# A change to a kernel

A Trainium2 kernel in raw Bass. Each change is traced through the code before it is run; then its result is given, and at the end why.

## The inputs

From the reference program:

~~~python
D_MODEL = 1024
BATCH = 1
SEQ = 256
DEPTH = 1
A_HEADS = 4
A_HEAD_DIM = 128
IDX_HEADS = 8
IDX_DIM = 64
TOPK_MAX = 256
B_HEADS = 4
B_KEY_DIM = 128
B_VAL_DIM = 128
B_CHUNK = 64
C_HEADS = 4
C_Q_RANK = 384
C_KV_RANK = 256
C_NOPE = 128
C_ROPE = 64
C_V = 128
ROPE_THETA = 10000.0
REL_BUCKETS = 32
REL_MAX_DIST = 128
D_FF = -(-8 * D_MODEL // (3 * 256)) * 256
QBLOCK = 128
EPS = 1e-6
N_BRANCH = 3
NEG_BIG = -1e30
LB_FLOOR = 1e-30
A_WIDTH = A_HEADS * A_HEAD_DIM
B_WIDTH = B_HEADS * B_VAL_DIM
C_WIDTH = C_HEADS * C_V
IN_SPLITS = (A_HEADS * A_HEAD_DIM, A_HEAD_DIM, A_HEAD_DIM,
             IDX_HEADS * IDX_DIM, IDX_DIM, IDX_HEADS,
             B_HEADS * B_KEY_DIM, B_HEADS * B_KEY_DIM,
             B_HEADS * B_VAL_DIM, B_HEADS * B_VAL_DIM,
             C_Q_RANK, C_KV_RANK, C_ROPE,
             N_BRANCH * D_MODEL)
IN_COLS = sum(IN_SPLITS)
PLE_DIM = 256
HEAD_DIM = 64
FOX_HEADS = 8
SB_HEADS = 8
FOX_WIDTH = FOX_HEADS * HEAD_DIM
D_FF_2 = 2816
def setup_inputs(seed=0):
    out = dict(first_inputs(seed))
    for name, value in second_inputs(seed + 1).items():
        if name != "x":
            out[name + "_2"] = value
    return out
def setup_inputs(seed=0):
    import zlib
    import numpy as np
    out = dict(_drawn_inputs(seed))
    spreads = {}
    factors = {'mla_q_norm': 8.0,
     'mla_kv_norm': 8.0,
     'hgrn_out_norm': 8.0,
     'attn_norm': 3.34,
     'ffn_norm': 5.05,
     'final_norm': 2.706,
     'ffn1_norm_2': 2.786,
     'forget_bias_2': 45.888,
     'q_norm_2': 8.0,
     'k_norm_2': 8.0,
     'ffn2_norm_2': 3.329,
     'ple_norm_2': 54.144}
    for name, (base, spread) in spreads.items():
        noise = np.random.default_rng([zlib.crc32(name.encode()), seed]).standard_normal(out[name].shape)
        drawn = base * np.exp(spread * noise) if base else spread * noise
        out[name] = __import__('jax').numpy.asarray(drawn.astype(out[name].dtype))
    for name, factor in factors.items():
        out[name] = (out[name] * factor).astype(out[name].dtype)
    return out
~~~

## The kernel

This version passes the check below. Parts that the changes do not touch are left out, as marked.

~~~python
from contextlib import ExitStack
import numpy as np
import concourse.bass as bass
from concourse import mybir
F32 = mybir.dt.float32
F32R = mybir.dt.float32r
I32 = mybir.dt.int32
ACT = mybir.ActivationFunctionType
ALU = mybir.AluOpType
AX = mybir.AxisListType
P = 128
T = 256
NT = T // P
D = 1024
KD = D // P
FF = 2816
KF = FF // P
A_H, B_H, C_H = 4, 4, 4
IDX_H, IDX_D = 8, 64
TOPK = 64
CHUNK = 64
QR, KVR, NOPE, ROPE = 384, 256, 128, 64
FOX_H, HD = 8, 64
# ... lines 24 to 29 left out
SLOT = 4 * FVL
# ... lines 31 to 84 left out
def stream_plan():
    tiles, first = [], {}
    def add(name, n, cols, half):
        first[name] = len(tiles)
        tiles.extend((name, i, cols, half) for i in range(n))
# ... lines 90 to 117 left out
TILES, FIRST = stream_plan()
BLOCKS, ENDS = {}, {}
# ... lines 120 to 136 left out
    for name, count, end in plan:
        BLOCKS[name] = n
# ... lines 139 to 193 left out
    steps("norm1")
    phase("w_gu0", KF); phase("w_dn0", 16)
    steps("norm2")
# ... lines 197 to 219 left out
    steps("norm5")
# ... lines 221 to 238 left out
def build(nc, a, out_t):
    with ExitStack() as ctx:
        sems = {}
        def S(name):
            if name not in sems:
                sems[name] = ctx.enter_context(nc.semaphore(name))
            return sems[name]
# ... lines 246 to 256 left out
        whi = fixed("whi", (2, SLOT), F32R)
        wlo = fixed("wlo", (2, SLOT), F32R)
        tmp = fixed("tmp", (4, T))
# ... lines 260 to 264 left out
        xr = fixed("xr", (T,))
        ones_row = fixed("ones_row", (T,))
        base = top[0]
        def arena(name, off, shape, dt=F32):
            assert base + 4 * (off + int(np.prod(shape))) <= nc.sbuf_usable_end, name
            return at(name, shape, base + 4 * off, dt)
# ... lines 271 to 287 left out
        iq = arena("iq", 12288, (4, T))
# ... lines 289 to 299 left out
        up1 = arena("up1", 14336, (4, T))
        bf = arena("bf", 16656, (B_H, T))
        bq = arena("bq", 17680, (B_H, T))
        bg = arena("bg", 18704, (B_H, T))
        bi = arena("bi", 19728, (NT, B_H * P))
# ... lines 305 to 341 left out
        sq_sum = arena("sq_sum", 20480, (T,))
        sq_ring2 = arena("sq_ring2", 20736, (2, T))
        sq_sum2 = arena("sq_sum2", 21248, (T,))
        xr1 = arena("xr1", 21504, (T,))
        ms1 = arena("ms1", 6144, (KD, 2 * T), F32R)
# ... lines 347 to 353 stand in the diff
        fq, fk, sq_, sk_ = (qk2[:, 4 * i:4 * i + 4, :] for i in range(4))
        fv = arena("fv", 4096, (NT, FOX_H * HD))
        sv = arena("sv", 5120, (NT, FOX_H * HD))
        gates2 = arena("gates2", 6144, (16, T))
        osplit2 = [arena(f"osplit2_{n}", 10240 + 2048 * i, (4, 2 * T), F32R) for i, n in enumerate(("fox", "sb"))]
        mixed2 = arena("mixed2", 14336, (KD, T))
        up2 = arena("up2", 16384, (4, T))
# ... lines 361 to 383 left out
        acc = [ctx.enter_context(nc.psum_tensor(f"acc{i}", [P, 512], F32)) for i in range(4)]
        area_a = ctx.enter_context(nc.psum_tensor("area_a", [P, 4, T], F32))
        area_t = ctx.enter_context(nc.psum_tensor("area_t", [P, 4, T], F32))
# ... lines 387 to 395 left out
        def causal(tt, c0):
            return con[:, c0 + (P if tt == 0 else 0):c0 + T]
        def free_value(g):
            if g in DONE_AFTER:
                return "block_done", DONE_AFTER[g]
            return "part_done", PARTS.index(g) + 1
        def norm_of(step):
            return VEC[{"norm0": "attn_norm", "norm1": "ffn_norm", "norm4": "mix_norm", "norm5": "ffn2_norm",
                        "norm6": "ple_norm"}[step]]
        def late_gain(step, k):
            c = 96 if step == "norm2" else norm_of(step)
            return (st if step == "norm2" else vec)[:, c + k:c + k + 1]
        SUMMED = {"norm1": "out1", "norm2": "dn0", "norm4": "dn1", "norm5": "out2", "norm6": "dn2"}
        SUMMED_NORMS = list(SUMMED)
        SQUARED = {BLOCKS[b] + k: (SUMMED_NORMS.index(n), k) for n, b in SUMMED.items() for k in range(KD)}
        VALUE_NORMS = ["norm0", "norm4"]
        RESIDUAL_OF = {s: (SUMMED[s], BLOCKS[SUMMED[s]]) for s in LATE_NORMS}
        LATE_BLOCK = {b + k: (s, k) for s, (_, b) in RESIDUAL_OF.items() for k in range(KD)}
# ... lines 414 to 424 stand in the diff
        def _(sp):
            e = EARLY_CONST
            sp.dma_start(con[:, 0:e], a["consts"][:, 0:e]).then_inc(S("con_loaded"), 16)
            xT = a["xT"].rearrange("k p t -> p k t")
# ... lines 429 to 442 left out
            def load(src, slot, n, lo_needed):
                sp.wait_ge(S("w_lo"), lo_needed)
                sp.dma_start(raw[:, slot, 0:n], src).then_inc(S(f"w_loaded{slot}"), 16)
# ... lines 446 to 451 left out
            def place_bias(tt):
                sp.wait_ge(S("bias_staged"), tt + 1)
                ks, c0 = P * (tt + 1), P * tt
                for m in range(4):
                    sp.dma_start(bias[m::4, :, c0:c0 + ks], stage[tt][:, ks * m:ks * m + ks])\
                        .then_inc(S("bias_placed"), 16)
            done = set()
            for g, (name, i, n, _) in enumerate(TILES):
                if name[2:4] in ("gu", "dn"):
                    if name not in done:
                        done.add(name)
                        load_run(name, KF if "gu" in name else 16)
                    if name == "w_gu0" and i == KF - 1:
                        sp.wait_ge(S("block_freed"), BLOCKS["gu0"] + 1)
                        sp.dma_start(fb[:], a["forget_bias"].partition_broadcast(P)).then_inc(S("fb_loaded"), 16)
                    if name == "w_gu2" and i == KF - 1:
                        sp.wait_ge(S("block_freed"), BLOCKS["gu2"] + 1)
                        sp.dma_start(praw[:], a["pT"].rearrange("k p t -> p k t")).then_inc(S("p_loaded"), 16)
                    continue
# ... lines 471 to 479 left out
        def _(pe):
            def mm(out, w, m, start, stop):
                return nc.tensor.matmul(out, w, m, start=start, stop=stop, skip_group_check=True)
            def one_region(bank, hi, lo, h, first, last):
# ... lines 484 to 506 stand in the diff
                for k in range(n_k):
                    c = c0 + k * pitch
                    hi_t = h[:, k0 + k, P * tt:P * tt + P]
                    lo_t = h[:, k0 + k, T + P * tt:T + P * tt + P]
                    mm(out, hi_t, whi[:, slot, c:c + width], first and k == 0, False)
                    mm(out, hi_t, wlo[:, slot, c:c + width], False, False)
                    m = mm(out, lo_t, whi[:, slot, c:c + width], False, last and k == n_k - 1)
# ... lines 514 to 516 left out
            def first_tile(g, n):
# ... lines 518 to 520 left out
                src = (ms1 if TILES[g][0] == "w_out1" else ms2) if mixed else hs
                for k in range(KD):
                    if mixed:
                        pe.wait_ge(S("ms_lo"), MS_BEFORE[g] + k + 1)
                    else:
# ... lines 526 to 538 stand in the diff
                t = take_t(name)
                i = SUMMED_NORMS.index(name)
                pe.wait_ge(S("squares_added"), (KD - 2) * (i + 1))
                mm(t[:, 0, :], ones, sq_sum[:], True, False)
                pe.wait_ge(S("square"), KD * (i + 1))
                m = mm(t[:, 0, :], ones, sq_ring[:, (KD - 1) % 2, :], False, True)
                if name == "norm2":
                    pe.wait_ge(S("squares2_added"), KD - 2)
                    mm(t[:, 1, :], ones, sq_sum2[:], True, False)
                    pe.wait_ge(S("square2"), KD)
                    m = mm(t[:, 1, :], ones, sq_ring2[:, (KD - 1) % 2, :], False, True)
                m.then_inc(S("t_full"), 1)
            def bank_free(n):
                if n >= 4:
                    pe.wait_ge(S("block_freed"), n - 3)
            def mixer_split(name, branch):
                if (name, branch) == ("w_up1", 1):
                    pe.wait_ge(S("hgrn_split"), 1)
                else:
                    last = {"w_up1": ("dsa_o", None, "mla_o"), "w_up2": ("fox_o1", "sb_o1")}[name][branch]
                    pe.wait_ge(S("a_freed"), TURN_A[last] + 1)
            def tile(g):
                name, i, _, _ = TILES[g]
                slot = g % 2
                first_of = {"w_projT_a": (BLOCKS["kpe_ik"], 2), "w_projT_b": (BLOCKS["projT_b"], 2),
                            "w_projT_c": (BLOCKS["bq"], 2), "w_projT_d": (BLOCKS["bg"], 2),
                            "w_gates1a": (BLOCKS["gates1a"], 2),
                            "w_gates1b": (BLOCKS["gates1b"], 2), "w_out1": (BLOCKS["out1"], 2),
                            "w_qk2": (BLOCKS["qk2"], 2), "w_gates2": (BLOCKS["gates2"], 2),
                            "w_out2": (BLOCKS["out2"], 2), "w_pg": (BLOCKS["pgp"], 2)}
# ... lines 569 to 572 left out
                elif name in first_of:
                    n0, per = first_of[name]
                    for b in range(per):
                        n = n0 + per * i + b
                        bank_free(n)
                        half_ready(g, b)
                        src = {"w_out1": ms1, "w_out2": ms2}.get(name, hs)
                        block_t(slot, b * KD * P, KD, n, src).then_inc(S("block_done"), 1)
                elif name in ("w_up1", "w_up2"):
                    n0, src = (BLOCKS["up1"], osplit) if name == "w_up1" else (BLOCKS["up2"], osplit2)
                    if i % 2 == 0:
                        mixer_split(name, i // 2)
                    for b in range(4):
# ... lines 586 to 588 left out
                        block_t(slot, b * 4 * P, 4, n, src[i // 2]).then_inc(S("block_done"), 1)
                elif name == "w_avw":
                    n0 = BLOCKS["avw"]
                    bank_free(n0 + 1)
                    for half in range(2):
                        half_ready(g, half)
                        for tt in range(NT):
                            m = block_n(slot, half * 4 * AVW, AVW, AVW, 4, n0 + tt, hs, tt, 4 * half,
                                        half == 0, half == 1)
                            if half:
                                m.then_inc(S("block_done"), 1)
                elif name in ("w_bi", "w_sv"):
                    n0 = BLOCKS[name[2:]]
                    if i == 0:
                        bank_free(n0 + 1)
                    for half in range(2):
                        half_ready(g, half)
                        for tt in range(NT):
                            m = block_n(slot, half * 1024, 512, 512, 2, n0 + tt, hs, tt, 4 * i + 2 * half,
                                        i == 0 and half == 0, i == 1 and half == 1)
                            if half and i:
                                m.then_inc(S("block_done"), 1)
                    if i == 0:
                        m.then_inc(S("part_done"), 1)
                elif name == "w_fvl":
                    n0 = BLOCKS["fvl"]
# ... lines 615 to 626 left out
                    else:
                        m.then_inc(S("block_done"), 4)
                elif name == "w_qb":
                    if i == 0:
                        pe.wait_ge(S("mla_split"), 1)
                    for b in range(3):
# ... lines 633 to 635 left out
                        block_t(slot, b * 3 * P, 3, n, cqs).then_inc(S("block_done"), 1)
                elif name == "w_kvb":
                    for b in range(4):
                        n = BLOCKS["kv_c"] + b
                        bank_free(n)
                        half_ready(g, 0)
                        block_t(slot, b * 2 * P, 2, n, ckvs).then_inc(S("block_done"), 1)
                    half_ready(g, 1)
                    for tt in range(NT):
                        n = BLOCKS["kv_c"] + 4 + tt
                        bank_free(n)
                        block_n(slot, 1024, 512, 512, 2, n, ckvs, tt).then_inc(S("block_done"), 1)
                elif name == "w_pp":
                    pe.wait_ge(S("p_split"), 2)
                    for b in range(KD):
                        n = BLOCKS["pgp"] + 8 + b
                        bank_free(n)
                        half_ready(g, b // 4)
                        block_t(slot, b * 2 * P, 2, n, ps).then_inc(S("block_done"), 1)
                else:
                    raise AssertionError(name)
            def gate_up(f):
                g0, n0 = FIRST[f"w_gu{f}"], BLOCKS[f"gu{f}"]
                first_tile(g0, n0)
                square_sums(("norm1", "norm2", "norm5")[f])
                for b in range(2):
                    bank_free(n0 + 2 + b)
                    half_ready(g0 + 1, b)
                    block_t((g0 + 1) % 2, b * KD * P, KD, n0 + 2 + b, hs).then_inc(S("block_done"), 1)
                with pe.Fori(1, KF // 2) as i:
                    for j in range(2):
                        for b in range(2):
                            pe.wait_ge(S("block_freed"), i * 4 + (n0 + 2 * j + b - 3))
                            pe.wait_ge(S("w_lo"), i * 4 + (2 * (g0 + j) + b + 1))
                            block_t((g0 + j) % 2, b * KD * P, KD, n0 + 2 * j + b, hs).then_inc(S("block_done"), 1)
            def down(f):
                g0, n0 = FIRST[f"w_dn{f}"], BLOCKS[f"dn{f}"]
                half = KF // 2
                with pe.Fori(0, 2) as i:
                    for o in range(4):
                        n, g = n0 + o, g0 + 2 * o
                        pe.wait_ge(S("block_freed"), i * 4 + (n - 3))
# ... lines 678 to 686 stand in the diff
            def take(step):
                if step in TURN_A and TURN_A[step]:
                    pe.wait_ge(S("a_freed"), TURN_A[step])
                return area_a
            def take_t(step):
# ... lines 692 to 695 left out
            def attend(step, pt0, pt1, value, turned, per_pair):
                pe.wait_ge(S("t_freed"), TURN_T[turned] + 1)
                o = take(step)
                for j in range(4):
                    h = j if step == "dsa_o" else HEAD_OF_SLOT[j]
                    if per_pair is None:
# ... lines 702 to 704 left out
                    mm(dst, value(0, h), pt0[:, j, :], True, False)
                    m = mm(dst[:, P:T], value(1, h), pt1[:, j, :], False, True)
# ... lines 707 to 715 left out
            def level(step):
# ... lines 717 to 719 left out
                for h in range(B_H):
                    for tt in range(NT):
                        at_ = slice(T * h + P * tt, T * h + P * tt + P)
                        if lv == 0:
                            w, m_ = hk[:, at_], flat(bq)[:, at_]
# ... lines 725 to 728 left out
            def bias_sums(i):
# ... lines 730 to 735 left out
                for piece in range(4):
                    if i < 2:
                        c, bank = 4 * i + piece, 0
                    else:
                        c, bank = 2 * (i - 2) + piece // 2, piece % 2
# ... lines 741 to 745 left out
            def step(name):
# ... lines 747 to 789 left out
                elif name == "rope_k":
                    have(BLOCKS["kpe_ik"])
                    o = take(name)
                    mm(o[:, 0, :], swap, kpe[:], True, True).then_inc(S("a_full"), 1)
# ... lines 794 to 837 left out
                elif name in ("norm_fq", "norm_fk"):
                    pe.wait_ge(S("head_squares"), 1)
                    t = flat(take_t(name))
                    first = 0 if name == "norm_fq" else 4 * T
# ... lines 842 to 845 left out
                elif name == "forget":
# ... lines 847 to 851 left out
                    mm(t[0:FOX_H, 0, P:T], flog[:, 1, :], tri[:, 0:P], False, True).then_inc(S("t_full"), 1)
# ... lines 853 to 896 left out
        SUM_DEST = {}
# ... lines 898 to 915 left out
        RESIDUAL = {BLOCKS[b] + k: (k, 1.0 if b in ("out1", "dn0") or b == "out2" else 0.5)
# ... lines 917 to 921 left out
        def _(act):
            def fn(out, in_, f, **kw):
                return nc.scalar.activation(out, in_, f, **kw)
            def link(ins):
                link.n += 1
                ins.then_inc(S("act_step"), 1)
                act.wait_ge(S("act_step"), link.n)
            link.n = 0
            flat = lambda v: v.rearrange("p a b -> p (a b)")
            def split_high(g, half):
# ... lines 932 to 940 left out
                fn(whi[:, g % 2, c], raw[:, g % 2, c], ACT.Copy).then_inc(S("w_hi"), 1)
            def square(n):
                i, k = SQUARED[n]
                act.wait_ge(S("block_freed"), n + 1)
# ... lines 945 to 949 left out
                if SUMMED_NORMS[i] == "norm2":
# ... lines 951 to 955 left out
            def residual_used(n):
                if n in LATE_BLOCK:
                    name, k = LATE_BLOCK[n]
                    act.wait_ge(S("block_freed"), n + 1)
                    fn(hs[:, k, 0:T], x[:, k, :], ACT.Copy, scale=late_gain(name, k)).then_inc(S("hs_hi"), 1)
                square(n)
            def mean_root(name):
                act.wait_ge(S("t_full"), TURN_T[name] + 1)
                if name == "norm2":
                    fn(xr1[:], area_t[:, 0, :], ACT.Sqrt, scale=1.0 / D, bias=epsb[:, 0:1])\
                        .then_inc(S("first_root"), 1)
                    act.wait_ge(S("means_joined"), 1)
                    fn(xr[:], xr[:], ACT.Sqrt, scale=1.0 / D).then_inc(S("t_freed"), 1)
                else:
                    fn(xr[:], area_t[:, 0, :], ACT.Sqrt, scale=1.0 / D, bias=epsb[:, 0:1]).then_inc(S("t_freed"), 1)
            def tile(g):
                split_high(g + 1, 0)
                split_high(g + 1, 1)
                if g == FIRST["w_pg"]:
                    mean_root("norm6")
                blocks = ENDING.get(g, [])
# ... lines 977 to 988 stand in the diff
            def gate_up(f):
                g0, n0 = FIRST[f"w_gu{f}"], BLOCKS[f"gu{f}"]
                def split_next(t, j, half):
                    if isinstance(t, int):
                        split_high(g0 + t + 1, half)
                        return
                    c = slice(half * KD * P, (half + 1) * KD * P)
# ... lines 996 to 1024 stand in the diff
                    body(i * 2 + 2, 0)
                    body(i * 2 + 3, 1)
                body(KF, 0, last=True)
            def down(f):
                for g in range(FIRST[f"w_dn{f}"], FIRST[f"w_dn{f}"] + 16):
                    tile(g)
            def hs_high(value_sem, value_base, src):
                for k in range(KD):
                    act.wait_ge(S(value_sem), value_base + k + 1)
                    fn(hs[:, k, 0:T], src(k), ACT.Copy).then_inc(S("hs_hi"), 1)
            def mixed_high(i, chunks):
                for k in chunks:
                    act.wait_ge(S("mixed"), (16, 24 + 8)[i - 1] + k + 1)
                    fn((ms1, ms2)[i - 1][:, k, 0:T], (mixed1, mixed2)[i - 1][:, k, :], ACT.Copy)\
                        .then_inc(S("ms_hi"), 1)
            def norm(name):
# ... lines 1041 to 1051 left out
                fn(xr[:], area_t[:, 0, :], ACT.Sqrt, scale=1.0 / D, bias=epsb[:, 0:1]).then_inc(S("t_freed"), 1)
                hs_high("h_value", KD * VALUE_NORMS.index(name), lambda k: tmp[:, k % 4, :])
# ... lines 1054 to 1067 left out
            def out_high(step, dst):
                act.wait_ge(S("a_full"), TURN_A[step] + 1)
                n = dst.shape[1]
                fn(dst, area_a[:, 0:n, :], ACT.Copy).then_inc(S("mix_hi"), 1)
# ... lines 1072 to 1077 left out
            def step(name):
# ... lines 1079 to 1097 left out
                elif name == "input_squares":
                    act.wait_ge(S("block_freed"), BLOCKS["projT_b"] + 10)
# ... lines 1100 to 1108 left out
                elif name == "mla_normed":
                    act.wait_ge(S("mla_value"), 1)
                    fn(cqs[:, :, 0:T], nval[:, 0:3, :], ACT.Copy)
                    fn(ckvs[:, :, 0:T], nval[:, 3:5, :], ACT.Copy).then_inc(S("mla_hi"), 1)
# ... lines 1113 to 1126 left out
                elif name in ("bias1", "bias5"):
                    act.wait_ge(S("t_full"), TURN_T[name] + 1)
                    out = stage[0 if name == "bias1" else 1]
                    fn(out[:], flat(area_t)[:, 0:out.shape[1]], ACT.Copy).then_inc(S("bias_staged"), 1)
# ... lines 1131 to 1139 left out
                elif name == "decay_xa":
                    act.wait_ge(S("block_freed"), BLOCKS["projT_b"] + 14)
# ... lines 1142 to 1156 left out
                elif name == "hgrn_n":
                    act.wait_ge(S("t_full"), TURN_T[name] + 1)
                    rms_factor(hx[1][:], flat(area_t), P, "t_freed")
                    act.wait_ge(S("block_freed"), BLOCKS["bg"] + 4)
                    fn(hx[0][:], flat(bg[:, :, :]), ACT.Silu).then_inc(S("hgrn_gate"), 1)
# ... lines 1162 to 1167 left out
                elif name.startswith("gate_sigmoid"):
                    first_block, b = name[12] == "1", int(name[14])
                    before = BLOCKS["gates2"] if not first_block else BLOCKS["gates1b"] - KD
                    act.wait_ge(S("block_freed"), before + (b + 1) * KD)
# ... lines 1172 to 1177 left out
                elif name == "head_squares":
                    act.wait_ge(S("block_freed"), BLOCKS["qk2"] + 8)
# ... lines 1180 to 1190 left out
                elif name == "log_forget":
                    act.wait_ge(S("block_freed"), BLOCKS["fvl"] + 4)
# ... lines 1193 to 1201 left out
                elif name.startswith("sb_s"):
# ... lines 1203 to 1205 left out
                    ks = keys(tt)
                    fn(s_z[:, :, 0:ks], area_a[:, :, 0:ks], ACT.Copy, scale=HD ** -0.5)
                    fn(s_a[:, :, 0:ks], area_a[:, :, 0:ks], ACT.Abs, scale=HD ** -0.5).then_inc(S("a_freed"), 1)
                    act.wait_ge(S("a_freed"), TURN_A[name] + 1)
                    link(fn(s_a[:, :, 0:ks], s_a[:, :, 0:ks], ACT.Exp, scale=-1.0))
                    fn(s_a[:, :, 0:ks], s_a[:, :, 0:ks], ACT.Ln, bias=1.0).then_inc(S("sb_log"), 1)
                elif name.startswith("sb_x"):
                    hg, tt = int(name[-2]), int(name[-1])
                    ks = keys(tt)
                    act.wait_ge(S("sb_arg"), 2 * hg + tt + 1)
                    fn(s_z[:, :, 0:ks], s_z[:, :, 0:ks], ACT.Exp).then_inc(S("sb_probs"), 1)
# ... lines 1217 to 1223 left out
                elif name == "split_p":
                    act.wait_ge(S("p_loaded"), 16)
                    fn(ps[:, :, 0:T], praw[:, :, :], ACT.Copy).then_inc(S("p_hi"), 1)
# ... lines 1227 to 1239 left out
        def _(dve):
            v = nc.vector
            flat = lambda w: w.rearrange("p a b -> p (a b)")
            def link(ins):
                link.n += 1
                ins.then_inc(S("dve_step"), 1)
                dve.wait_ge(S("dve_step"), link.n)
            link.n = 0
            def split_low(g, half):
                if g >= len(TILES):
                    return
                _, _, n, mid = TILES[g]
                dve.wait_ge(S("w_hi"), 2 * g + half + 1)
# ... lines 1253 to 1288 stand in the diff
                        late_low(n - 1)
                elif n in GATED:
                    u = GATED[n]
                    if KD + 4 <= u < 24 or u >= 24 + KD + 4:
                        dve.wait_ge(S("mixed"), u - 3)
                    dve.wait_ge(S("gates_on"), u // KD + 1)
                    g = gates[:, u, :] if u < 24 else gates2[:, u - 24, :]
                    v.tensor_tensor(SUM_DEST[n], bank[:, 0:T], g, ALU.mult).then_inc(S("block_freed"), 1)
                elif n in SUM_DEST and n < BLOCKS["pgp"] + 8:
                    v.tensor_tensor(SUM_DEST[n], bank[:, 0:T], xr[:], ALU.mult).then_inc(S("block_freed"), 1)
                elif n in SUM_DEST:
                    k = n - BLOCKS["pgp"] - 8
                    dve.wait_ge(S("ple_gate"), 1)
                    v.tensor_tensor(pp[:, k % 2, :], bank[:, 0:T], pg[:, k, :], ALU.mult)\
                        .then_inc(S("block_freed"), 1)
                    dve.wait_ge(S("block_freed"), n + 1)
                    v.tensor_tensor(x[:, k, :], x[:, k, :], pp[:, k % 2, :], ALU.add).then_inc(S("out_ready"), 1)
                elif n - BLOCKS["avw"] in (0, 1):
                    tt = n - BLOCKS["avw"]
                    v.tensor_copy(av[:, tt, :], bank[:, 0:P])
                    v.tensor_copy(iw[:, tt, :], bank[:, P:AVW]).then_inc(S("block_freed"), 1)
                elif n - BLOCKS["fvl"] in (2, 3):
                    dve.wait_ge(S("fb_loaded"), 16)
                    v.tensor_tensor(flog[:, n - BLOCKS["fvl"] - 2, :], bank[:, 0:FOX_H], fb[:], ALU.add)\
                        .then_inc(S("block_freed"), 1)
                else:
                    for name, buf, first in (("bi", bi, 0), ("kv_c", vc, 4), ("fvl", fv, 0), ("sv", sv, 0)):
                        if n - BLOCKS[name] - first in (0, 1):
                            v.tensor_copy(buf[:, n - BLOCKS[name] - first, :], bank[:, :])\
                                .then_inc(S("block_freed"), 1)
# ... lines 1319 to 1321 left out
            def tile(g):
                split_low(g + 1, 0)
                split_low(g + 1, 1)
                if g == FIRST["w_pg"]:
                    mean_factor("norm6")
                for n in ENDING.get(g, []):
# ... lines 1328 to 1334 stand in the diff
                        return
                    c = slice(half * KD * P, (half + 1) * KD * P)
# ... lines 1337 to 1362 stand in the diff
                    if not first:
# ... lines 1364 to 1380 stand in the diff
                for g in range(FIRST[f"w_dn{f}"], FIRST[f"w_dn{f}"] + 16):
                    tile(g)
            HS_ORDER = ("norm0", "norm1", "norm2", "norm4", "norm5", "norm6")
            def hs_low(name, k, src):
                dve.wait_ge(S("hs_hi"), KD * HS_ORDER.index(name) + k + 1)
                v.tensor_tensor(hs[:, k, T:2 * T], src, hs[:, k, 0:T].bitcast(F32), ALU.subtract)\
# ... lines 1387 to 1398 left out
            def mean_factor(name):
                if name == "norm2":
                    dve.wait_ge(S("t_full"), TURN_T[name] + 1)
                    dve.wait_ge(S("first_root"), 1)
                    link(v.tensor_tensor(xr[:], xr1[:], xr1[:], ALU.mult))
                    v.scalar_tensor_tensor(xr[:], xr[:], EPS * D, area_t[:, 1, :], ALU.mult, ALU.add)\
                        .then_inc(S("means_joined"), 1)
                dve.wait_ge(S("t_freed"), TURN_T[name] + 1)
                link(v.reciprocal(xr[:], xr[:]))
            def norm(name):
# ... lines 1409 to 1411 left out
                mean_factor(name)
                g = norm_of(name)
                for k in range(KD):
                    if k >= 2:
                        hs_low(name, k - 2, tmp[:, (k - 2) % 4, :])
                    v.scalar_tensor_tensor(tmp[:, k % 4, :], x[:, k, :], vec[:, g + k:g + k + 1], xr[:],
                                           ALU.mult, ALU.mult).then_inc(S("h_value"), 1)
                for k in (KD - 2, KD - 1):
                    hs_low(name, k, tmp[:, k % 4, :])
# ... lines 1421 to 1429 left out
            def bucket_mask(i):
# ... lines 1431 to 1435 left out
                ks, n = keys(tt), 2048 // keys(tt)
# ... lines 1437 to 1441 left out
            def bucket_steps():
# ... lines 1443 to 1449 left out
                hi, lo = (z[:, 28:156].rearrange("p (g c) -> p g c", c=32)[:, :, 0:A_H] for z in (zhi, zlo))
                link(v.tensor_copy(hi, zval[:, :, :]))
                v.tensor_tensor(lo, zval[:, :, :], hi.bitcast(F32), ALU.subtract).then_inc(S("drel_split"), 1)
            def top(part, tt):
                ks = keys(tt)
                sc, wk = score[:, 0:ks], work[:, 0:ks]
                best = st[:, 80:88]
                if part == "a":
                    dve.wait_ge(S("a_freed"), TURN_A[f"idx{tt}1"] + 1)
                    dve.wait_ge(S("block_freed"), BLOCKS["avw"] + 2)
# ... lines 1460 to 1492 left out
            def exponents(lv):
# ... lines 1494 to 1508 left out
                else:
                    b4 = hb[:].rearrange("p (h c j) -> p h c j", h=B_H, j=CHUNK)
                    e4 = e.rearrange("p (h c j) -> p h c j", h=B_H, j=CHUNK)
                    for c in range(2):
                        last = b4[:, :, c, CHUNK - 1:CHUNK].to_broadcast([P, B_H, CHUNK])
# ... lines 1514 to 1528 left out
            def step(name):
# ... lines 1530 to 1541 left out
                elif name.startswith("dsa_s"):
                    tt = int(name[5])
                    ks = keys(tt)
# ... lines 1545 to 1559 left out
                elif name == "mla_normed":
                    dve.wait_ge(S("t_freed"), TURN_T["mla_norm"] + 1)
                    for k in range(5):
                        src = cq[:, k, :] if k < 3 else ckv[:, k - 3, :]
# ... lines 1564 to 1576 left out
                elif name.startswith("mla_s"):
                    tt = int(name[5])
                    ks = keys(tt)
# ... lines 1580 to 1600 left out
                elif name == "level_m0":
# ... lines 1602 to 1606 left out
                    dve.wait_ge(S("block_freed"), BLOCKS["bq"] + 4)
# ... lines 1608 to 1614 left out
                elif name.startswith("lev") and not name.startswith("level"):
# ... lines 1616 to 1620 left out
                    src = (area_a if in_a else area_t)[:, :, :].rearrange("p h (t n) -> p (h t) n", n=P)
# ... lines 1622 to 1650 left out
                elif name == "log_forget":
                    dve.wait_ge(S("forget_log"), 1)
                    dve.wait_ge(S("block_freed"), BLOCKS["fvl"] + 4)
# ... lines 1654 to 1659 left out
                elif name.startswith("fox_s"):
                    hg, tt = int(name[-2]), int(name[-1])
                    ks = keys(tt)
# ... lines 1663 to 1683 left out
            def tables():
# ... lines 1685 to 1689 left out
                src = ang
                for c in two_pi:
                    link(v.scalar_tensor_tensor(rest[:], turns[:], -c, src[:], ALU.mult, ALU.add))
                    src = rest
# ... lines 1694 to 1734 left out
            def stick_breaking(name):
                hg, tt = int(name[-2]), int(name[-1])
                ks, n = keys(tt), 2 * hg + tt + 1
# ... lines 1738 to 1769 left out
        def _(pool):
            def gated_sums(up, mixed, block0, blocks, mixed_before):
                for u in range(blocks):
                    branch, k = u // KD, u % KD
                    pool.wait_ge(S("block_freed"), block0 + u + 1)
# ... lines 1775 to 1815 left out
def kernel(**inputs):
# ... lines 1817 to 1821 left out
    aq, ak, av, iq, ik, iw, bq, bf, bi, bg, cq, ckv, kpe, gl = np.split(w, np.cumsum(sizes)[:-1].tolist(), axis=1)
# ... lines 1823 to 1867 left out
    fq, fk, fv, fl, sq, sk, sv, gf, gs = np.split(w, np.cumsum(sizes)[:-1].tolist(), axis=1)
# ... lines 1869 to 1889 left out
~~~

## The check

Each version is built for the chip and then run in the instruction-level simulator with its race detector on. The run must end, and the outputs must be finite and agree with the reference within bounds. A version can fail by a data race, a semaphore race, a deadlock, NaN or inf, wrong values, a read of memory that it has not written, or a refusal by the build. The simulator fills memory that was never written with NaN and refuses most reads of bytes that still belong to an earlier tile.

## Change 1, to the kernel above

~~~diff
--- before.py
+++ after.py
@@ -347,7 +347,6 @@
         ms2 = arena("ms2", 0, (KD, 2 * T), F32R)
         hid = arena("hid", 0, (KF, 2 * T), F32R)
         gbuf = arena("gbuf", 11264, (2, T))
-        ubuf = arena("ubuf", 11776, (2, T))
         sbuf = arena("sbuf", 12288, (2, T))
         hbuf = arena("hbuf", 12800, (2, T))
         qk2 = arena("qk2", 0, (16, T))
@@ -414,11 +413,8 @@
         HS_BEFORE = {FIRST[n]: KD * i for i, n in enumerate(
             ("w_projT_a", "w_gu0", "w_gu1", "w_fvl", "w_gu2", "w_pg"))}
         MS_BEFORE = {FIRST[n]: KD * i for i, n in enumerate(("w_out1", "w_out2"))}
-        ONE = {BLOCKS[b] + k for b, c in (("kpe_ik", 2), ("iq", 4), ("projT_b", 14), ("bq", 4), ("bg", 4),
-                                         ("gates1a", 8), ("q_c", 6), ("kv_c", 4), ("gates1b", 16), ("up1", 24),
-                                         ("out1", 8), ("qk2", 16), ("gates2", 16), ("up2", 16), ("out2", 8),
-                                         ("pgp", 16)) for k in range(c)}
-        ONE |= {BLOCKS[b] + k for b in ("dn0", "dn1", "dn2") for k in (3, 7)}
+        TOKEN_MAJOR = {BLOCKS[b] + k for b, ks in (("avw", (0, 1)), ("bi", (0, 1)), ("kv_c", (4, 5)),
+                                                   ("fvl", (0, 1, 2, 3)), ("sv", (0, 1))) for k in ks}
         GATED = {BLOCKS[b] + k: u + k for b, c, u in (("up1", 24, 0), ("up2", 16, 24)) for k in range(c)}
         block = ctx.enter_context(nc.Block())
         @block.sync
@@ -484,23 +480,11 @@
                 mm(bank[:, 0:T], hi, h[:, 0:T], first, False)
                 mm(bank[:, 0:T], hi, h[:, T:2 * T], False, False)
                 return mm(bank[:, 0:T], lo, h[:, 0:T], False, last)
-            def block_t(slot, c0, n_k, n, h, k0=0, first=True, last=True, one=None):
-                bank = acc[n % 4]
+            def block_t(slot, c0, n_k, n, h, k0=0, first=True, last=True):
                 for k in range(n_k):
                     c = c0 + k * P
-                    if n in ONE if one is None else one:
-                        m = one_region(bank, whi[:, slot, c:c + P], wlo[:, slot, c:c + P], h[:, k0 + k, :],
-                                       first and k == 0, last and k == n_k - 1)
-                        continue
-                    hi = (bank[:, :], whi[:, slot, c:c + P], h[:, k0 + k, :])
-                    lo = (bank[:, 0:T], wlo[:, slot, c:c + P], h[:, k0 + k, 0:T])
-                    begin, end = first and k == 0, last and k == n_k - 1
-                    if end:
-                        mm(*lo, False, False)
-                        m = mm(*hi, begin, True)
-                    else:
-                        mm(*hi, begin, False)
-                        m = mm(*lo, False, False)
+                    m = one_region(acc[n % 4], whi[:, slot, c:c + P], wlo[:, slot, c:c + P], h[:, k0 + k, :],
+                                   first and k == 0, last and k == n_k - 1)
                 return m
             def block_n(slot, c0, pitch, width, n_k, n, h, tt, k0=0, first=True, last=True):
                 out = acc[n % 4][:, 0:width]
@@ -526,13 +510,8 @@
                         pe.wait_ge(S("hs_lo"), HS_BEFORE[g] + k + 1)
                     for b in range(2):
                         c = (b * KD + k) * P
-                        if n in ONE:
-                            m = one_region(acc[(n + b) % 4], whi[:, g % 2, c:c + P], wlo[:, g % 2, c:c + P],
-                                           src[:, k, :], k == 0, k == KD - 1)
-                        else:
-                            mm(acc[(n + b) % 4][:, :], whi[:, g % 2, c:c + P], src[:, k, :], k == 0, False)
-                            m = mm(acc[(n + b) % 4][:, 0:T], wlo[:, g % 2, c:c + P], src[:, k, 0:T], False,
-                                   k == KD - 1)
+                        m = one_region(acc[(n + b) % 4], whi[:, g % 2, c:c + P], wlo[:, g % 2, c:c + P],
+                                       src[:, k, :], k == 0, k == KD - 1)
                         if k == KD - 1:
                             m.then_inc(S("block_done"), 1)
             def square_sums(name):
@@ -678,9 +657,9 @@
                         for part in range(2):
                             pe.wait_ge(S("hid_lo"), KF * f + half * (part + 1))
                             pe.wait_ge(S("w_lo"), i * 16 + (2 * (g + part) + 1))
-                            block_t((g + part) % 2, 0, 6, n, hid, half * part, part == 0, False, o == 3)
+                            block_t((g + part) % 2, 0, 6, n, hid, half * part, part == 0, False)
                             pe.wait_ge(S("w_lo"), i * 16 + (2 * (g + part) + 2))
-                            m = block_t((g + part) % 2, 6 * P, 5, n, hid, half * part + 6, False, part == 1, o == 3)
+                            m = block_t((g + part) % 2, 6 * P, 5, n, hid, half * part + 6, False, part == 1)
                             m.then_inc(S("block_done" if part else "part_done"), 1)
             def have(*blocks):
                 pe.wait_ge(S("block_freed"), max(blocks) + 1)
@@ -977,12 +956,9 @@
                 for n in blocks:
                     if n in SQUARED and SQUARED[n][1]:
                         residual_used(n - 1)
-                    if n in ONE and n in SUM_DEST and n not in GATED and n < BLOCKS["pgp"]:
+                    if n in SUM_DEST and n not in GATED and n < BLOCKS["pgp"]:
                         act.wait_ge(S("block_done"), n + 1)
-                        fn(SUM_DEST[n], acc[n % 4][:, 0:T], ACT.Copy).then_inc(S("half_copied"), 1)
-                    elif n not in ONE and (n in SUM_DEST or n in RESIDUAL):
-                        act.wait_ge(S("block_done"), n + 1)
-                        fn(tmp[:, n % 4, :], acc[n % 4][:, T:2 * T], ACT.Copy).then_inc(S("half_copied"), 1)
+                        fn(SUM_DEST[n], acc[n % 4][:, 0:T], ACT.Copy).then_inc(S("copied"), 1)
                 if g == FIRST["w_pg"] + 3:
                     act.wait_ge(S("block_freed"), BLOCKS["pgp"] + 8)
                     fn(flat(pg[:, :, :]), flat(pg[:, :, :]), ACT.Sigmoid).then_inc(S("ple_gate"), 1)
@@ -996,29 +972,20 @@
                     if half == 0:
                         act.wait_ge(S(f"w_loaded{1 - j}"), (t - j) * 8 + (16 * ((g0 + j + 1) // 2) + 16))
                     fn(whi[:, 1 - j, c], raw[:, 1 - j, c], ACT.Copy).then_inc(S("w_hi"), 1)
-                def copy_half(t, j, b):
-                    k = (n0 + 2 * j + b) % 4
-                    act.wait_ge(S("block_done"), t * 2 + (n0 + b + 1))
-                    fn(tmp[:, k, :], acc[k][:, T:2 * T], ACT.Copy).then_inc(S("half_copied"), 1)
                 def body(t, j, first=False, second=False, last=False):
+                    if second:
+                        mean_root(("norm1", "norm2", "norm5")[f])
+                        split_next(t, j, 0)
+                        split_next(t, j, 1)
                     if not first:
-                        if second:
-                            copy_half(0, 0, 1)
-                            mean_root(("norm1", "norm2", "norm5")[f])
-                            split_next(t, j, 0)
-                            split_next(t, j, 1)
-                        act.wait_ge(S("gate_scaled"), t + KF * f)
+                        act.wait_ge(S("block_freed"), t * 2 + (n0 - 1))
                         fn(sbuf[:, 1 - j, :], gbuf[:, 1 - j, :], ACT.Silu).then_inc(S("silu"), 1)
-                        if not second:
-                            copy_half(t - 1, 1 - j, 1)
                     if not last and not second:
                         split_next(t, j, 0)
                         split_next(t, j, 1)
                     if not first:
-                        act.wait_ge(S("hid_value"), t + KF * f)
+                        act.wait_ge(S("block_freed"), t * 2 + n0)
                         fn(hid[:, t - 1, 0:T], hbuf[:, 1 - j, :], ACT.Copy).then_inc(S("hid_hi"), 1)
-                    if not last:
-                        copy_half(t, j, 0)
                 body(0, 0, first=True)
                 body(1, 1, second=True)
                 with act.Fori(0, KF // 2 - 1) as i:
@@ -1253,36 +1220,27 @@
                 c = slice(0, mid) if half == 0 else slice(mid, n)
                 v.tensor_tensor(wlo[:, g % 2, c], raw[:, g % 2, c], whi[:, g % 2, c].bitcast(F32), ALU.subtract)\
                     .then_inc(S("w_lo"), 1)
-            halves = [0]
+            copies = [0]
             def read_block(n):
-                if n in ONE and n in SUM_DEST and n not in GATED and n < BLOCKS["pgp"]:
-                    halves[0] += 1
-                    dve.wait_ge(S("half_copied"), halves[0])
+                if n in SUM_DEST and n not in GATED and n < BLOCKS["pgp"]:
+                    copies[0] += 1
+                    dve.wait_ge(S("copied"), copies[0])
                     dve.sem_inc(S("block_freed"), 1)
                     return
                 if 0 <= n - BLOCKS["dn1"] < KD:
                     k = n - BLOCKS["dn1"]
                     g = VEC["final_norm"] + k
                     link(v.scalar_tensor_tensor(x[:, k, :], x[:, k, :], vec[:, g:g + 1], xr1[:], ALU.mult, ALU.mult))
-                if n not in ONE and (n in SUM_DEST or n in RESIDUAL):
-                    halves[0] += 1
-                    dve.wait_ge(S("half_copied"), halves[0])
-                    bank, t = acc[n % 4][:, 0:T], tmp[:, n % 4, :]
-                else:
-                    dve.wait_ge(S("block_done"), n + 1)
-                    bank, t = acc[n % 4], None
+                dve.wait_ge(S("block_done"), n + 1)
+                bank = acc[n % 4]
                 if n in RESIDUAL:
                     k, scale = RESIDUAL[n]
                     if n in LATE_BLOCK and LATE_BLOCK[n][0] in ("norm1", "norm5"):
                         v.scalar_tensor_tensor(x[:, k, :], bank[:, 0:T], scale, x[:, k, :], ALU.mult, ALU.add)\
                             .then_inc(S("block_freed"), 1)
                     else:
-                        if t is None:
-                            t = tmp[:, n % 4, :]
-                            link(v.tensor_tensor(t, bank[:, 0:T], xr[:], ALU.mult))
-                        else:
-                            link(v.tensor_tensor(t, t, bank, ALU.add))
-                            link(v.tensor_tensor(t, t, xr[:], ALU.mult))
+                        t = tmp[:, n % 4, :]
+                        link(v.tensor_tensor(t, bank[:, 0:T], xr[:], ALU.mult))
                         v.scalar_tensor_tensor(x[:, k, :], t, scale, x[:, k, :], ALU.mult, ALU.add)\
                             .then_inc(S("block_freed"), 1)
                     if n in LATE_BLOCK and k:
@@ -1328,7 +1286,6 @@
                     read_block(n)
             def gate_up(f):
                 g0, n0 = FIRST[f"w_gu{f}"], BLOCKS[f"gu{f}"]
-                c0 = halves[0]
                 def split_next(t, j, half):
                     if isinstance(t, int):
                         split_low(g0 + t + 1, half)
@@ -1337,26 +1294,23 @@
                     dve.wait_ge(S("w_hi"), t * 2 + (2 * g0 + half + 3))
                     v.tensor_tensor(wlo[:, 1 - j, c], raw[:, 1 - j, c], whi[:, 1 - j, c].bitcast(F32),
                                     ALU.subtract).then_inc(S("w_lo"), 1)
-                def sum_halves(t, j, b):
-                    k = (n0 + 2 * j + b) % 4
-                    dve.wait_ge(S("half_copied"), t * 2 + (c0 + b + 1))
-                    v.tensor_tensor((gbuf, ubuf)[b][:, j, :], acc[k][:, 0:T], tmp[:, k, :], ALU.add)\
+                def gate(t, j):
+                    dve.wait_ge(S("block_done"), t * 2 + (n0 + 1))
+                    v.tensor_tensor(gbuf[:, j, :], acc[(n0 + 2 * j) % 4][:, 0:T], xr[:], ALU.mult)\
                         .then_inc(S("block_freed"), 1)
-                def scale_gate(t, j):
-                    dve.wait_ge(S("block_freed"), t * 2 + (n0 + 1))
-                    v.tensor_tensor(gbuf[:, j, :], gbuf[:, j, :], xr[:], ALU.mult).then_inc(S("gate_scaled"), 1)
+                def gated(t, j):
+                    dve.wait_ge(S("block_done"), t * 2 + (n0 + 2))
+                    dve.wait_ge(S("silu"), t + (KF * f + 1))
+                    v.tensor_tensor(hbuf[:, j, :], acc[(n0 + 2 * j + 1) % 4][:, 0:T], sbuf[:, j, :], ALU.mult)\
+                        .then_inc(S("block_freed"), 1)
                 def body(t, j, first=False, second=False, last=False):
+                    if second:
+                        mean_factor(("norm1", "norm2", "norm5")[f])
+                        gate(0, 0)
+                        split_next(t, j, 0)
+                        split_next(t, j, 1)
                     if not first:
-                        sum_halves(t - 1, 1 - j, 1)
-                        if second:
-                            mean_factor(("norm1", "norm2", "norm5")[f])
-                            scale_gate(0, 0)
-                            split_next(t, j, 0)
-                            split_next(t, j, 1)
-                        dve.wait_ge(S("silu"), t + KF * f)
-                        dve.wait_ge(S("block_freed"), t * 2 + n0)
-                        v.tensor_tensor(hbuf[:, 1 - j, :], sbuf[:, 1 - j, :], ubuf[:, 1 - j, :], ALU.mult)\
-                            .then_inc(S("hid_value"), 1)
+                        gated(t - 1, 1 - j)
                     if not last and not second:
                         split_next(t, j, 0)
                         split_next(t, j, 1)
@@ -1364,17 +1318,14 @@
                         dve.wait_ge(S("hid_hi"), t + KF * f)
                         v.tensor_tensor(hid[:, t - 1, T:2 * T], hbuf[:, 1 - j, :], hid[:, t - 1, 0:T].bitcast(F32),
                                         ALU.subtract).then_inc(S("hid_lo"), 1)
-                    if not last:
-                        sum_halves(t, j, 0)
-                        if not first:
-                            scale_gate(t, j)
+                    if not last and not first:
+                        gate(t, j)
                 body(0, 0, first=True)
                 body(1, 1, second=True)
                 with dve.Fori(0, KF // 2 - 1) as i:
                     body(i * 2 + 2, 0)
                     body(i * 2 + 3, 1)
                 body(KF, 0, last=True)
-                halves[0] += 2 * KF
             def down(f):
                 if f == 1:
                     link(v.reciprocal(xr1[:], xr1[:]))
~~~

### Trace

1. The diff, hunk by hunk.
- Arena: `ubuf` (offset 11776) removed; nothing else moves.
- `ONE` removed; `TOKEN_MAJOR` added.
- `block_t` and `first_tile`: every block goes through `one_region`, three matmuls into `bank[:, 0:T]`, where some blocks used a 512-wide matmul plus a 256-wide one.
- `down` (PE): the `one` argument is dropped.
- ACT `tile`: the copy of columns `T:2*T` to `tmp` is removed; `half_copied` becomes `copied`.
- ACT `gate_up`: `copy_half` removed; `gate_scaled` and `hid_value` waits become `block_freed` waits; `split_next` stays.
- DVE `read_block`: `halves` becomes `copies`; RESIDUAL reads `bank[:, 0:T]` directly into `tmp`.
- DVE `gate_up`: `sum_halves` and `scale_gate` become `gate` and `gated`, reading PSUM and incrementing `block_freed`.

2. Arithmetic of the single region. `one_region` issues hi·hi, hi·lo, lo·hi into columns 0..255, with `first and k == 0` as start. Previously hi·lo landed in columns 256..511 and was added later. The sum is the same. In `down`, the start flag is true only at part 0, k=0 of the first call (`first = part == 0`), and the second call passes False. The bank keeps accumulating across both parts, so no value is lost.

3. Does dropping `n in ONE` widen the ACT copy to blocks of other layouts? `n in SUM_DEST and n not in GATED` now decides. In `read_block` the `avw`, `fvl`, `bi`, `kv_c` and `sv` branches come after `elif n in SUM_DEST`, so the passing code could reach them only if those blocks were not in `SUM_DEST`. The same predicate stands on ACT and DVE, so `copied` and `copies[0]` step together. `TOKEN_MAJOR` is used by no printed line. The lines filling `SUM_DEST` are left out.

4. RESIDUAL in `dn` blocks: `link(v.tensor_tensor(t, bank[:, 0:T], xr[:], ALU.mult))`, then the scaled add into `x` with the `block_freed` increment. `wait_ge(S("block_done"), n + 1)` precedes the PSUM read, and `link` orders the read of `t` after its write. One PSUM operand and one SBUF operand are legal on VectorE.

5. Counters in `gate_up`. Block n0+2t is gate t, n0+2t+1 is up t. `gate(t)` raises `block_freed` to n0+2t+1, `gated(t)` to n0+2t+2.
- t=0: `gate(0, 0)` runs in DVE body(1) after `mean_factor`. ACT body(1) waits `block_freed` ≥ 2+n0-1 = n0+1, so `gbuf[0]` is ready; `silu` becomes KF·f+1; `gated(0)` waits for 0+KF·f+1. It agrees.
- t=2: ACT waits n0+3 (gate 1), then n0+4 (gated 1).
- last: t=22 waits n0+43 and n0+44; 44 blocks in all. It agrees.

6. Could these waits form a cycle? PE trip i=1, j=0 needs `block_freed` ≥ n0+1 and n0+2, given by `gate(0)` and `gated(0)`. `gated(0)` needs `silu` from ACT body(1), and both need `mean_root`; its `t_full` comes from `square_sums`, placed after `first_tile` and before block n0+2. ACT issues the split of tile g0+2 before its SiLU, and DVE takes `gate(0)` before waiting on that `w_hi`. No cycle is found.

7. Buffers on DVE and ACT. `gate(t)` rewrites `gbuf[j]`, last read by SiLU t-2, which `gated(t-2)` awaited through `silu`. `gated(t)` rewrites `hbuf[j]`, read by ACT for t-2 and awaited through `hid_hi`. `sbuf` is rewritten by SiLU t only after ACT waited for `gated(t-1)`, and DVE read it for t-2 before that. The low part reads `hbuf` after `hid_hi`, itself after the `block_freed` of its writer.

8. Waits that left with `copy_half`. In the old ACT body, `copy_half(t - 1, 1 - j, 1)` stood before `split_next(t, j, 0)`. It waited `block_done` ≥ (t-1)·2+n0+2, meaning up t-1 was finished. Did anything else depend on it? `split_next` with a loop variable takes the branch after the `isinstance(t, int)` test. It waits only for `w_loaded`, then writes `whi[:, 1 - j, c]`, tile t+1 into slot 1-j. Tile t-1 sits in that slot, and PE reads it in `block_t((g0 + j) % 2, b * KD * P, ...)`: columns 0..1023 for gate t-1, 1024..2047 for up t-1.

9. First loop trip, t=2, j=0. ACT waits `block_freed` ≥ 4+n0-1 = n0+3, set by `gate(1)`, which waits `block_done` ≥ 2+n0+1 = n0+3: block n0+2 only. ACT runs SiLU into `sbuf[1]`, then `split_next(2, 0, 0)` writes `whi[:, 1, 0:1024]`, whose reader is the finished gate block. Next `split_next(2, 0, 1)` writes `whi[:, 1, 1024:2048]`. Block n0+3 (up 1) reads those columns as its stationary operand; its completion is `block_done` = n0+4. ACT has waited for nothing at that value. The `block_freed` ≥ n0+4 wait, which would imply it, stands after the splits, before the `hid` copy.

10. Does another path order them? `w_loaded` comes from SP, whose `load` waits on `w_lo`, raised by DVE subtractions. Tile 1's `w_lo` precedes PE's use of it. Tile 2's was raised in DVE body(1) after `gate(0)`, before `gated(1)` waits for up 1. So `w_lo` carries no completion of block n0+3. The `load_run` lines are left out, but `w_lo` for tile 3 itself depends on ACT's later write, so it cannot supply the order. The Trainium skill's overview says engines run in parallel and synchronise only through semaphores, and that unsynced access to the same memory is a hazard.

11. Middle trip t=11, j=1: ACT waits n0+21 (gate 10), while up 10 is block n0+21 and finishes at `block_done` n0+22. The same gap occurs in slot 0. At t=21 the split of the first `dn` tile meets up 20. Body(1) differs: integer t goes to `split_high`, whose own waits are partly left out.

12. Is `wlo` exposed too? DVE calls `gated(t - 1, 1 - j)` before its split, and that waits `block_done` ≥ (t-1)·2+n0+2. The low half stays ordered; only ACT's `whi` write lost its order.

13. Weighing: counts, buffers and arithmetic agree, and no deadlock appears. The unordered pair is ACT writing `whi` columns 1024..2047 against PE reading them in the up block, from the first loop trip of the first gate/up phase. No wait orders it on any schedule. Wrong values could follow, but the race detector should meet the pair first. The forecast is a data race.

Verdict before the run: it fails with a data race (chance of passing: 4 in 100).

### Result

The version failed with a data race.

~~~text
RaceCondition: Single-core race (core 0)
WRITE(whi_52) without proper synchronization with prior op READ(whi_52) which is PE instruction #2217, but this WRITE is only synchronized with PE instructions through #2215.
Prior Instruction I-3067 :  PE Matmult out=[dt.float32@acc3_set:[[512, 128], [1, 256]]] in=[dt.float32r@hs_50_set+256:[[4096, 128], [1, 256]], dt.float32r@whi_52_set+3104:[[4160, 128], [1, 128]]] start_tensor_calc=False stop_tensor_calc=False tile_size=(128, 128) tile_position=(0, 0) 
Current Instruction I-7197 : ACT Activation out=[dt.float32r@whi_52_set+3104:[[4160, 128], [1, 1024]]] in=[dt.float32@raw_51_set+3104:[[4160, 128], [1, 1024]], 0, 1, 0] func=ActivationFunctionType.Copy  update:S[w_hi]++1
~~~

## Trying a fix

Steps 8 and 9 found this fault. The message's ACT write at `whi` offset 3104, 1024 elements wide, is slot 1's upper half; PE #2217 reads it for block n0+3, and ACT knows PE only through #2215. The upper split needs a `block_done` wait at `t * 2 + n0`.

~~~diff
--- before.py
+++ after.py
@@ -972,4 +972,6 @@
                     if half == 0:
                         act.wait_ge(S(f"w_loaded{1 - j}"), (t - j) * 8 + (16 * ((g0 + j + 1) // 2) + 16))
+                    if half == 1:
+                        act.wait_ge(S("block_done"), t * 2 + n0)
                     fn(whi[:, 1 - j, c], raw[:, 1 - j, c], ACT.Copy).then_inc(S("w_hi"), 1)
                 def body(t, j, first=False, second=False, last=False):
~~~

Up block t-1 raises `block_done` to n0+2t, so the wait covers every reader of the upper columns, for both slots and for t=21. That block needs only tile t-1's splits and earlier freed banks, so no cycle appears. The lower half is covered by `gate(t-1)`. The integer branches rely on `split_high`, whose waits are likely in left-out lines, and body(1) also has `t_full`. A second race hidden by the first is the main risk. Chance of passing: 88 in 100.

The patched version passed the check.

The pass confirms that the added wait removes the reported race and brings no deadlock; the patched version was not run on a chip. It cures the fault: the upper split again follows up block t-1, an order the kernel had before, and the removed PSUM copies stay removed. "for block n0+3" assumes the first loop trip, which is likely but not printed. The forecast guessed at the left-out waits of `split_high`; no run tested them alone.

## Why change 1 failed

Engines meet only through semaphores, as the Trainium skill's overview states, so columns of a weight slot may be rewritten only after a wait that covers their last reader. Before the change, `copy_half(t - 1, 1 - j, 1)` gave that wait, although it was there to read PSUM. The `block_freed` wait that now stands before the split took the place of the `gate_scaled` wait, and it proves tile t-1's gate block but not its up block. A chip could multiply by the next tile's weights (not run).

The trace in hindsight. Step 9 decided it: `gate(1)` proves block n0+2 only, and ACT has waited for nothing at n0+4.

Recounted: t=11 gives n0+21 against n0+22, and t=22 gives n0+43 and n0+44. Step 12's "only ACT's `whi` write lost its order" holds. Its reason, `gated` before the split, fits the loop trips only: in body(1) DVE splits before `gated(0)`, but `t_full` follows `first_tile` on PE, so tile g0's blocks are finished.

Step 10 leaned on the omitted `load_run` and step 3 on the omitted `SUM_DEST`. The failing run settles the first; the pass of the patched version, which adds only one wait, shows no fault from the second in that run.

To carry over. When a change removes an operation together with its wait, such as a PSUM copy, list what that wait also protected: here it guarded the reuse of the weight slot that the same matmul block was reading, and the replacement wait covered the block before it.
